# A change to a kernel

A Trainium2 kernel in raw Bass. Each change is traced through the code before it is run; then its result is given, and at the end why.

## The inputs

From the reference program:

~~~python
D_MODEL = 1024
BATCH = 1
SEQ = 512
DEPTH = 2
EPS = 1e-6
DA_HEADS = 8
DA_QK_DIM = 64
DA_V_DIM = 2 * DA_QK_DIM
DA_WIDTH = DA_HEADS * DA_V_DIM
Q_BLOCK = 128
ML_HEADS = 4
ML_QK_DIM = 128
ML_V_DIM = 256
ML_WIDTH = ML_HEADS * ML_V_DIM
ML_CHUNK = 128
CONV_WIDTH = 4
SG_GROUPS = 8
SG_CHUNK = 128
SG_WIDTH = 2 * D_MODEL
SG_GROUP_DIM = SG_WIDTH // SG_GROUPS
EVEN_SIZES = (
    DA_HEADS * 2 * DA_QK_DIM,
    DA_HEADS * 2 * DA_QK_DIM,
    DA_WIDTH,
    DA_WIDTH,
    2 * ML_HEADS * ML_QK_DIM,
    ML_WIDTH,
    ML_HEADS,
    ML_HEADS,
    ML_WIDTH,
    ML_WIDTH,
)
EVEN_IN = sum(EVEN_SIZES)
ODD_SIZES = (SG_WIDTH, SG_WIDTH, SG_WIDTH)
ODD_IN = sum(ODD_SIZES)
DEPTH_2 = 1
N_META = 16
CONV_WIDTH_2 = 3
D_CONV = D_MODEL
CONV_GROUPS = 16
SB_HEAD_DIM = 64
SB_HEADS = 16
D_ATTN = SB_HEADS * SB_HEAD_DIM
N_BRANCH = 2
D_IN = 3 * D_CONV + 3 * D_ATTN + N_BRANCH * D_MODEL
D_FF = 2816
RMS_EPS = 1e-6
_drawn_inputs = setup_inputs
def setup_inputs(seed=0):
    out = dict(first_inputs(seed))
    for name, value in second_inputs(seed + 1).items():
        if name != "x":
            out[name + "_2"] = value
    return out
def setup_inputs(seed=0):
    import zlib
    import numpy as np
    out = dict(_drawn_inputs(seed))
    spreads = {}
    factors = {'l0_b_igate': 64.0,
     'l0_conv_b': 3.16,
     'l0_lambda_q2': 5.565,
     'l0_lambda_k2': 27.493,
     'b_gate_2': 8.0,
     'l0_lambda_q1': 64.0,
     'l0_lambda_k1': 64.0}
    for name, (base, spread) in spreads.items():
        noise = np.random.default_rng([zlib.crc32(name.encode()), seed]).standard_normal(out[name].shape)
        drawn = base * np.exp(spread * noise) if base else spread * noise
        out[name] = __import__('jax').numpy.asarray(drawn.astype(out[name].dtype))
    for name, factor in factors.items():
        out[name] = (out[name] * factor).astype(out[name].dtype)
    return out
~~~

## The kernel

This version passes the check below. Parts that the changes do not touch are left out, as marked.

~~~python
import math
from contextlib import ExitStack
import concourse.bass as bass
from concourse import mybir
ALU = mybir.AluOpType
ACT = mybir.ActivationFunctionType
F32 = mybir.dt.float32
F32R = mybir.dt.float32r
BF16 = mybir.dt.bfloat16
AX_X = mybir.AxisListType.X
P = 128
EPS = 1e-6
# ... lines 13 to 41 left out
):
    _, T, D = x.shape
    KD = D // P
    NT = T // P
    NM = meta_tokens_2.shape[0]
    TF = NM + T
    MA = 4
    A0 = NM - MA
# ... lines 50 to 58 left out
    SG = l1_w_spatial.shape[0]
# ... lines 60 to 90 left out
        for name, src in rows:
# ... lines 92 to 95 left out
    with ExitStack() as ctx:
        def sem(name):
            return ctx.enter_context(nc.semaphore(name))
        def sems(stage, names):
            return {n: sem(f"{stage}_{n}") for n in names.split()}
# ... lines 101 to 116 left out
        ident = sb(const, "ident", [P, P])
        ones = sb(const, "ones", [P, P])
# ... lines 119 to 165 left out
        acc = sb(w_, "acc", [P, TF])
        sq = sb(w_, "sq", [P, 2, TF])
        dg_hi = sb(w_, "dg_hi", [P, NT, P], F32R)
        dg_lo = sb(w_, "dg_lo", [P, NT, P], F32R)
        rbs = sb(w_, "rbs", [P, TF])
        xn = sb(w_, "xn", [P, 2, TF])
# ... lines 172 to 234 left out
        wsp = sb(b_, "wsp", [P, SG, P])
        brow = sb(b_, "brow", [1, SG, P])
        w_ = again(W, NORM_BYTES)
        wspT = sb(w_, "wspT", [P, SG, P])
        bsp = sb(w_, "bsp", [P, SG, P])
# ... lines 240 to 293 left out
        zz = bank("zz", 2)
        tt = bank("tt")
        oo = bank("oo")
        aux = bank("aux")
        rb = bank("rb")
        banks = [pj[:, 0, :], pj[:, 1, :], zz[:, 0, :], zz[:, 1, :], tt[:, 0, :], oo[:, 0, :], aux[:, 0, :], rb[:, 0, :]]
        x_in = [sem(f"x_in{t}") for t in range(NT)]
        raw_in = [sem(f"raw_in{s}") for s in range(NSLOT)]
        hi_done = sem("hi_done")
        lo_done = sem("lo_done")
        tile_done = sem("tile_done")
# ... lines 305 to 311 stand in the diff
        ML = sems("mlstm", "conv_in conv silu_t qk v vturned vtok kturned ktok rows spread dmask enm products weights "
                           "update state den num tanh_o h square sums mean power diag spread_r tanh_z zs y yhi "
                           "ylo")
        SV = sems("spatial", "loaded masked turned half gelu sums mean power")
        SU = sems("gating", "gelu tanh z scaled mixed y yhi ylo")
        MX = sems("mix", "half q k v b c x g conv vturned vtok z log w a turned probsT pv o ychi yclo pc "
                         "meta_step ahi alo pa mhi mlo meta")
        GATE_STEP = {name: i + 1 for i, name in enumerate("f log rows weights turned columns".split())}
        LAM_STEP = {name: i + 1 for i, name in enumerate("dots products exp lam".split())}
        META_STEP = {name: i + 1 for i, name in enumerate(
            "even scores logs weights probs turned probsT values out".split())}
        FF = sems("ffn", "half u conv gelu y yhi ylo sum turned copied")
# ... lines 324 to 327 left out
        MZ = MO + D
        MIX_COLS = (3 * D, 4 * D, 5 * D, 0, D, 2 * D, 6 * D, 7 * D)
        HALF = [slice(0, TA // 2), slice(TA // 2, TA)]
# ... lines 331 to 340 stand in the diff
        def column(name, k=0):
            r, at = col[name]
            return cols[r][:, bass.ds(at + k, 1)]
        block = ctx.enter_context(nc.Block())
        @block.sync
        def _(sp):
            for t in range(NT):
                sp.dma_start(xt[:, t, :], x[0, t * P:(t + 1) * P, :]).then_inc(x_in[t], 16)
            def fetch(n, it, per, src):
                slot, _ = weight_slot(n, it, per)
                sp.wait_ge(lo_done, n + per * it + 1)
                sp.dma_start(raw[:, slot], src).then_inc(raw_in[slot], 16)
            fetch(G_0, 0, 0, weight_tile(l0_w_in, MG))
            with sp.Fori(0, HD) as i:
                for b, c in enumerate(DIFF_COLS):
# ... lines 356 to 391 left out
            for k in range(KD):
                sp.wait_ge(FF["copied"], k + 1)
# ... lines 394 to 397 left out
        def _(pool):
# ... lines 399 to 411 left out
            pool.affine_select(out=mask_meta[:], in_=mask_meta[:], compare_op=ALU.is_ge, fill=MASKED, base=A0 - 1,
                               pattern=[[-1, NM]], channel_multiplier=1).then_inc(S["consts"], 1)
            for r in (1, 2):
                for name, src in ROWS[r]:
                    a = col[name][1]
                    pool.dma_start(vrow[a:a + src.shape[0], r, :], src).then_inc(S["rows_in"], 16)
            pool.dma_start(mt[:, :], meta_tokens_2).then_inc(S["meta_in"], 16)
            def power(mean, done, n, meta=0):
                pool.wait_ge(mean, n)
# ... lines 421 to 426 stand in the diff
                power(DA["mean"], DA["power"], i + 1)
# ... lines 428 to 433 stand in the diff
            pool.dma_start(brow[:], l1_b_spatial.rearrange("(a g) t -> a g t", a=1)).then_inc(SV["loaded"], 16)
# ... lines 435 to 443 stand in the diff
            link = Chain(act, act_chain)
            def split(n, it=0, per=0):
                slot, turn = weight_slot(n, it, per)
# ... lines 447 to 449 left out
            def finished(n, it=0, per=0):
                act.wait_ge(tile_done, n + per * it + NSLOT + 1)
            def squares(q, c0, c1, ready):
# ... lines 453 to 462 stand in the diff
                if meta:
                    act.activation(rbs[:, NM - meta:NM], aux[:, 0, 16:16 + meta], ACT.Copy, scale=scale)
                act.activation(rbs[:, NM:TF], rb[:, 0, :], ACT.Copy, scale=scale).then_inc(N["copied"], 1)
            def round_x(r, c0, c1):
                for k in range(KD):
                    act.wait_ge(N["scaled"], KD * r + k + 1)
                    act.activation(x_hi[:, k, c0:c1], xn[:, k % 2, c0:c1], ACT.Copy).then_inc(N["rounded"], 1)
            for name, src in ROWS[0]:
                a = col[name][1]
                act.dma_start(vrow[a:a + src.shape[0], 0, :], src).then_inc(S["first_in"], 16)
            for j, v in enumerate((l0_lambda_q1, l0_lambda_k1, l0_lambda_q2, l0_lambda_k2)):
                act.dma_start(lamv[:, j, :], v.rearrange("(a d) -> a d", a=1)).then_inc(S["first_in"], 16)
            for j, v in enumerate((l0_b_igate, l0_b_fgate)):
                act.dma_start(bif[:, j:j + 1], v.rearrange("(d a) -> d a", a=1)).then_inc(S["first_in"], 16)
# ... lines 477 to 483 stand in the diff
            split(G_0 + AHEAD)
            finished(G_0)
            act.activation(gate[:], pj[0:2 * HM, 0, :], ACT.Copy).then_inc(G["copied"], 1)
            act.wait_ge(G["copied"], 1)
# ... lines 488 to 510 left out
            def head(hd, par, proj=True, prev=True, prev2=True):
                for b in range(4):
# ... lines 513 to 518 left out
                    if b == 2 and prev2:
                        act.wait_ge(DA["pv"], (hd - 1) * NT)
                        act.activation(osq[:], oo[:, 0, :], ACT.Square).then_inc(DA["square"], 1)
# ... lines 522 to 556 left out
            def ml_head(hd, tail=True):
# ... lines 558 to 581 left out
                act.wait_ge(ML["spread"], hd * 3 + 3)
# ... lines 583 to 587 left out
                act.activation(m_enm[:], oo[:, 0, :], ACT.Exp, scale=-1.0).then_inc(ML["enm"], 1)
# ... lines 589 to 608 left out
            def project(tile0, q, rounds):
                with act.Fori(0, rounds) as i:
                    for f in range(2):
                        for b in range(2):
                            split(tile0 + 2 * f + b + AHEAD, i, 4)
                        finished(tile0 + 2 * f + 1, i, 4)
                        act.wait_ge(N["added"], i * 2 + (added(q) + f))
                        act.activation(sq[:, f, NM:TF], pj[:, f, :], ACT.Square).then_inc(N["squared"], 1)
# ... lines 617 to 625 stand in the diff
                for b in range(2):
                    if b == 0:
                        act.wait_ge(SV["half"], i * 2 + (c // 2 + 1))
                    else:
                        finished(V_0 + c + 1, i, 4)
                    act.activation(gv[:, bass.ds(i * 4 + c, 2), 2 * b:2 * b + 2, :].rearrange("p f t n -> p t f n"),
                                   pj[:, b, :].rearrange("p (t f n) -> p t f n", t=2, f=2),
                                   ACT.Gelu_apprx_tanh).then_inc(SV["gelu"], 1)
# ... lines 634 to 649 left out
            uz(0, 0, 0, prev=False)
            uz(1, 0, 2)
            with act.Fori(1, KD) as i:
                uz(i * 2, i, 0)
# ... lines 654 to 660 stand in the diff
            def logs(pr, e):
                n = NM + (e % NT + 1) * P
                z = zz[:].rearrange("p b n -> p (b n)")[:, 512 - NM:512 - NM + n]
# ... lines 664 to 669 left out
            def weights(pr, e):
                n, j = NM + (e % NT + 1) * P, pr * 8 + e
                act.wait_ge(MX["w"], j + 1)
                need(act, MX["turned"], j)
# ... lines 674 to 754 left out
            for f in range(KD):
                split(W_0 + f + AHEAD)
                for hf in range(2):
# ... lines 758 to 763 left out
                    if f >= 2 and hf == 0:
                        act.wait_ge(N["added"], added(5) + f)
                    ins = act.activation(sq[:, f % 2, sl], pj[:, hf, 0:HN], ACT.Square)
                    ins.then_inc(N["squared"] if hf else MX["meta"], 1)
# ... lines 768 to 808 left out
            for j, m in enumerate(DOWN_ORDER):
                act.wait_ge(FF["sum"], j + 1)
                if j >= 2:
                    act.wait_ge(N["added"], added(7) + j)
                act.activation(sq[:, j % 2, NM:TF], banks[m], ACT.Square).then_inc(N["squared"], 1)
            spread(7)
            for k in range(KD):
                act.wait_ge(FF["turned"], k + 1)
                act.activation(ob[:, :, k * P:(k + 1) * P], pj[:, k % 2, :].rearrange("p (t n) -> p t n", t=NT),
                               ACT.Copy).then_inc(FF["copied"], 1)
        @block.tensor
        def _(pe):
# ... lines 821 to 838 left out
            for t in range(NT):
                pe.wait_ge(x_in[t], 16)
                for k in range(KD):
                    ins = pe.transpose(banks[k][:, t * P:(t + 1) * P], xt[:, t, k * P:(k + 1) * P], ident[:])
                    if t == NT - 1:
                        ins.then_inc(S["turned"], 1)
            pe.wait_ge(S["copied"], 1)
            pe.wait_ge(S["meta_in"], 16)
            for k in range(KD):
                ins = pe.transpose(pj[:, 0, k * NM:(k + 1) * NM], mt[:, k * P:(k + 1) * P], ident[0:NM, 0:NM])
            ins.then_inc(S["turned"], 1)
            pe.wait_ge(S["first_in"], 16 * N_FIRST_LOADS)
            pe.wait_ge(S["rows_in"], 16 * N_ROW_LOADS)
            pe.wait_ge(S["copied"], KD)
            for r, n in enumerate(nrows):
                ins = pe.transpose(pj[:, 1, r * P:r * P + n], vrow[0:n, r, :], ident[0:n, 0:n])
            ins.then_inc(S["turned"], 1)
            def norm_sums(q, meta=0):
                pe.wait_ge(N["added"], added(q) + KD + 1)
                for t in range(NT):
                    ins = pe.matmul(aux[:, 0, t:t + 1], acc[:, NM + t * P:NM + (t + 1) * P], ones[:, 0:1],
                                    start=(t == 0), stop=(t == NT - 1 and not meta), skip_group_check=True)
                if meta:
# ... lines 862 to 879 stand in the diff
                pe.wait_ge(diag, 2 * n)
                pe.matmul(rb[:, 0, :], ones_r[:], lo[:], start=False, stop=True).then_inc(done, 1)
            def norm_spread(q, meta=0):
                if meta:
                    pe.wait_ge(N["diag"], 2 * q + 1)
                    pe.matmul(aux[:, 0, 16:16 + meta], ones[0:meta, :], dgm[0:meta, 0:meta], start=True, stop=True)
                spread_rows(dg_hi, dg_lo, N["diag"], q + 1, N["spread"])
            norm_sums(0)
            norm_spread(0)
            pe.wait_ge(S["lam_step"], LAM_STEP["dots"])
            pe.matmul(aux[:, 0, 8:10], ones[0:1, :], lamd[:], start=True, stop=True).then_inc(S["lam_step"], 1)
            def abreast(ready, products):
                pe.wait_ge(lo_done, products[-1][0] + NSLOT + 1)
                for k in range(KD):
                    ready(k)
                    for n, dst, hi, lo, tok, done in products:
# ... lines 896 to 901 left out
            pe.wait_ge(S["copied"], KD + 2)
# ... lines 903 to 915 left out
            def scores(hd, qt, par):
# ... lines 917 to 922 left out
                for c in range(2):
                    r = slice(c * QD, (c + 1) * QD)
                    ins = pe.matmul(zz[:, c, 0:n], qT[r, par, qt * P:n], kT[r, par, 0:n], start=False, stop=True,
                                    skip_group_check=True)
                ins.then_inc(DA["scores"], 1)
            def turn_probs(hd, qt):
# ... lines 929 to 933 left out
                ins.then_inc(DA["turned"], 1)
# ... lines 935 to 945 left out
            def head(hd, par, proj=True, prev=True, prev2=True):
                for b in range(4):
# ... lines 948 to 960 left out
                    if proj and (b or prev):
                        if b == 0:
                            need(pe, DA["v"], hd)
                        elif b == 1:
                            if prev:
                                pe.wait_ge(DA["zs"], hd)
                            else:
                                pe.wait_ge(G["copied"], 1)
# ... lines 969 to 976 left out
                    if b == 2 and prev2:
                        pe.wait_ge(DA["square"], hd - 1)
                        pe.wait_ge(G["step"], GATE_STEP["columns"])
# ... lines 980 to 1005 left out
            def ml_head(hd, tail=True):
# ... lines 1007 to 1027 left out
                pe.matmul(tt[:, 0, :], m_sel[:], r_iw[:], start=True, stop=True).then_inc(ML["spread"], 1)
                pe.matmul(oo[:, 0, :], m_sel[:], r_mt[:], start=True, stop=True).then_inc(ML["spread"], 1)
                pe.matmul(zz[:, 0, :], m_sel[:], r_nm[:], start=True, stop=True)
                for c in range(NT):
                    ins = pe.matmul(zz[:, 0, c * P:(c + 1) * P], ident_b[:], mask_ge[:], start=False, stop=(c == NT - 1),
                                    skip_group_check=True)
                ins.then_inc(ML["spread"], 1)
# ... lines 1035 to 1081 left out
            def project(tile0, q, banks_free, hi, lo, ready, middle=None):
                def run(i, first):
                    for f in range(2):
                        for b in range(2):
# ... lines 1086 to 1088 left out
                            elif b == 0:
                                pe.wait_ge(N["taken"], i * 2 + (KD * (q // 2) + f - 1))
# ... lines 1091 to 1095 left out
                with pe.Fori(1, KD // 2) as i:
                    run(i, False)
            project(O_0, 1, lambda f: pe.wait_ge(ML["zs"], 2 * HM), y_hi, y_lo,
                    lambda k: pe.wait_ge(DA["ylo"], HD) if k < KD else pe.wait_ge(ML["ylo"], k - KD + 1),
# ... lines 1100 to 1114 stand in the diff
                pe.wait_ge(N["squared"], 3 * KD)
                for k in range(KD):
                    pe.wait_ge(N["split"], KD + k + 1)
                    for t in range(NT):
                        dst = pj[:, t // 2, (t % 2) * 2 * P:(t % 2 + 1) * 2 * P]
                        tok = slice(NM + t * P, NM + (t + 1) * P)
                        pe.matmul(dst, x_hi[:, k, tok], w_hi[:, slot:slot + 2, k, :], start=(k == 0 and t % 2 == 0),
                                  stop=False, skip_group_check=True)
                        pe.matmul(dst, x_lo[:, k, tok], w_hi[:, slot:slot + 2, k, :], start=False, stop=False,
                                  skip_group_check=True)
                        ins = pe.matmul(dst, x_hi[:, k, tok], w_lo[:, slot:slot + 2, k, :], start=False,
                                        stop=(k == KD - 1), skip_group_check=True)
                        if t == 1 and k == KD - 1:
                            ins.then_inc(SV["half"], 1)
                ins.then_inc(tile_done, 2)
            def v_unit(c, i):
# ... lines 1131 to 1133 left out
                for t in range(NT):
                    dst = pj[:, t // 2, (t % 2) * 2 * P:(t % 2 + 1) * 2 * P]
                    tok = slice(NM + t * P, NM + (t + 1) * P)
                    if t % 2 == 0:
                        pe.wait_ge(SV["gelu"], i * 4 + (c - 1 + t // 2))
                    for k in range(KD):
                        pe.matmul(dst, x_hi[:, k, tok], w_hi[:, slot:slot + 2, k, :], start=(k == 0), stop=False)
                        pe.matmul(dst, x_lo[:, k, tok], w_hi[:, slot:slot + 2, k, :], start=False, stop=False)
                        ins = pe.matmul(dst, x_hi[:, k, tok], w_lo[:, slot:slot + 2, k, :], start=False,
                                        stop=(k == KD - 1))
                    if t == 1:
                        ins.then_inc(SV["half"], 1)
                ins.then_inc(tile_done, 2)
            v_first()
            v_unit(2, 0)
# ... lines 1149 to 1154 stand in the diff
                else:
                    pe.wait_ge(SU["gelu"], f)
                product(U_0 + c, i, 4, pj[:, (U_0 + c) % 2, :], xh, xl)
                if not first:
                    pe.wait_ge(SU["z"], f)
                product(U_0 + c + 1, i, 4, pj[:, (U_0 + c + 1) % 2, :], xh, xl)
                pe.wait_ge(SU["scaled"], f + 1)
                for t in range(NT):
                    ins = pe.matmul(zz[:, c // 2, t * P:(t + 1) * P], gvs[:, c // 2, t, :], wspT[:, bass.ds(i, 1), :],
# ... lines 1164 to 1168 left out
                uz(i * 2, i, 0)
                uz(i * 2 + 1, i, 2)
            project(R_0, 3, lambda f: pe.wait_ge(SU["z" if f == (U_0 + 1) % 2 else "gelu"], 2 * KD), s_hi, s_lo,
# ... lines 1172 to 1178 stand in the diff
                    for hf in range(2):
                        free(hf)
                    toks = [slice(at + hf * width, at + (hf + 1) * width) for hf in range(2)]
# ... lines 1182 to 1186 left out
                for hf in range(2):
# ... lines 1188 to 1191 left out
                    dst = pj[:, hf, 0:width]
                    for k in range(KD):
                        pe.matmul(dst, w_hi[:, slot, k, :], hi[:, k, tok], start=(k == 0), stop=False)
# ... lines 1195 to 1197 left out
            def item_scores(pr, e, par):
# ... lines 1199 to 1206 left out
                pe.matmul(zz[:, 1, 0:(qt + 1) * P], s_q[r, par, q0:q0 + P], s_k[r, par, NM:NM + (qt + 1) * P],
                          start=False, stop=True, skip_group_check=True).then_inc(MX["z"], 1)
            def turn_item(pr, e):
# ... lines 1210 to 1215 left out
                ins.then_inc(MX["turned"], 1)
            def item_values(pr, e, par):
                j, c, qt = pr * 8 + e, e // NT, e % NT
                r = slice(c * QD, (c + 1) * QD)
                dst = oo[r, 0, qt * P:(qt + 1) * P]
# ... lines 1221 to 1226 left out
                pe.matmul(dst, s_vmp[:, par, r], s_aTm[:], start=False, stop=True).then_inc(MX["pv"], 1)
# ... lines 1228 to 1319 left out
            for f in range(KD):
                def free(hf):
                    if f == 0:
                        pe.wait_ge(MX["pa"], 3 * KD - 2 + hf)
                    elif hf == 0:
                        pe.wait_ge(MX["meta"], f)
                    else:
                        pe.wait_ge(N["squared"], 5 * KD + f)
                halves(W_0 + f, 0, 0, MX["half"], m_hi, m_lo, 0, HN, free,
# ... lines 1329 to 1335 stand in the diff
                    pe.wait_ge(FF["u"], f * 2 + (hf - 1))
                if first and c == 0:
                    abreast(lambda k: pe.wait_ge(N["split"], 3 * KD + k + 1),
                            [(F_0, pj[:, 0, 0:HN], x_hi, x_lo, slice(A0, A0 + HN), FF["half"]),
                             (F_0, pj[:, 1, 0:HN], x_hi, x_lo, slice(A0 + HN, TF), tile_done),
                             (F_0 + 1, zz[:, 0, :], x_hi, x_lo, real, tile_done)])
                    return
                halves(F_0 + c, i, 4, FF["half"], x_hi, x_lo, A0, HN, free)
                if not first:
                    pe.wait_ge(FF["y"], f - 1)
                product(F_0 + c + 1, i, 4, zz[:, c // 2, :], xh, xl)
# ... lines 1347 to 1374 left out
            for k in range(KD):
                pe.wait_ge(N["residual"], 3 * KD + k + 1)
                if k >= 2:
                    pe.wait_ge(FF["copied"], k - 1)
                for t in range(NT):
                    ins = pe.transpose(pj[:, k % 2, t * P:(t + 1) * P], h[:, k, NM + t * P:NM + (t + 1) * P], ident[:])
                ins.then_inc(FF["turned"], 1)
        @block.vector
        def _(dve):
            link = Chain(dve, dve_chain)
            dve.sem_inc(lo_done, NSLOT)
            link(dve.memset(ones[:], 1.0))
            dve.tensor_copy(ones_r[:], ones[:])
            dve.memset(half[:], -0.5).then_inc(S["ones"], 1)
# ... lines 1389 to 1393 left out
            def add_squares(q, k, c0, c1):
                dve.wait_ge(N["squared"], k + KD * q + 1)
                dve.wait_ge(N["added"], k + (added(q) + 1))
# ... lines 1397 to 1406 stand in the diff
                dve.wait_ge(N["power"], q + 1)
                if meta:
                    dve.tensor_scalar(dgm[0:meta, 0:meta], ident[0:meta, 0:meta], rstd[0:meta, NT:NT + 1], None,
                                      ALU.mult)
                diagonals(dg_hi, dg_lo, N["diag"])
            def diagonals(hi, lo, done):
                link(dve.tensor_copy(rs_hi[:], rstd[:, 0:NT]))
                link(dve.tensor_tensor(rs_lo[:], rstd[:, 0:NT], rs_hi[:].bitcast(F32), ALU.subtract))
                for dst, r in ((hi, rs_hi), (lo, rs_lo)):
# ... lines 1416 to 1427 stand in the diff
                rest_x(r, KD - 1, c0, c1)
            def rest_x(r, k, c0, c1):
                dve.wait_ge(N["rounded"], KD * r + k + 1)
# ... lines 1431 to 1439 stand in the diff
            dve.memset(acc[:], 0.0).then_inc(N["added"], 1)
            for k in range(KD):
                dve.wait_ge(S["turned"], k + 1)
                dve.tensor_copy(h[:, k, NM:TF], banks[k]).then_inc(S["copied"], 1)
# ... lines 1444 to 1446 left out
            dve.wait_ge(S["turned"], KD + 1)
            dve.tensor_copy(h[:, :, 0:NM], pj[:, 0, 0:KD * NM].rearrange("p (k t) -> p k t", k=KD)).then_inc(S["copied"], 1)
            dve.wait_ge(S["turned"], KD + 2)
            for r, n in enumerate(nrows):
                ins = dve.tensor_copy(cols[r][:], pj[:, 1, r * P:r * P + n])
            ins.then_inc(S["copied"], 1)
            for j in range(2):
                link(dve.tensor_tensor(lamp[:, j, :], lamv[:, 2 * j, :], lamv[:, 2 * j + 1, :], ALU.mult))
            dve.tensor_reduce(lamd[:], lamp[:], AX_X, ALU.add).then_inc(S["lam_step"], 1)
# ... lines 1456 to 1458 left out
            dve.wait_ge(S["copied"], KD + 2)
# ... lines 1460 to 1470 left out
            def gate_steps(b):
                if b == 0:
                    dve.wait_ge(G["copied"], 1)
                    dve.tensor_scalar(gi[:], gate[0:HM, :], bif[:, 0:1], None, ALU.add)
                    dve.wait_ge(G["moved_f"], 16)
                    dve.tensor_scalar(gf[:], gf[:], bif[:, 1:2], None, ALU.add).then_inc(G["step"], 1)
                if b == 2:
# ... lines 1478 to 1490 left out
                    dve.tensor_tensor(g_mt[:], gb[:], gm[:], ALU.add).then_inc(G["step"], 1)
            def gate_columns():
# ... lines 1493 to 1501 left out
                dve.wait_ge(G["step"], GATE_STEP["turned"])
# ... lines 1503 to 1521 left out
            def copy_turned(hd, qt):
                j = hd * NT + qt
                dve.wait_ge(DA["turned"], j + 1)
                need(dve, DA["pv"], j)
                dve.tensor_copy(paT[:, 0:qt + 1, :].rearrange("p a b -> p (a b)"),
                                tt[:, 0, 0:(qt + 1) * P]).then_inc(DA["probsT"], 1)
            def head(hd, par, proj=True, prev=True, prev2=True):
                for b in range(4):
                    if b == 3 and prev2:
                        dve.wait_ge(DA["power"], hd - 1)
# ... lines 1532 to 1548 left out
                    if b == 2 and prev2:
                        dve.wait_ge(DA["square"], hd - 1)
                        dve.tensor_copy(o_sb[:], oo[:, 0, :]).then_inc(DA["o"], 1)
                        dve.wait_ge(DA["sums"], hd - 1)
                        dve.tensor_scalar(ms[:, 0:NT], aux[:, 0, 0:NT], 1.0 / P, EPS, ALU.mult,
                                          ALU.add).then_inc(DA["mean"], 1)
                    if b == 3 and prev2:
                        dve.wait_ge(DA["spread"], hd - 1)
# ... lines 1557 to 1562 left out
                    if b == 3 and proj:
# ... lines 1564 to 1566 left out
                        dve.tensor_copy(vtok[:, par].rearrange("p a b -> p (a b)"), aux[:, 0, :]).then_inc(DA["vtok"], 1)
# ... lines 1568 to 1608 left out
            def ml_head(hd, tail=True):
# ... lines 1610 to 1612 left out
                dve.tensor_tensor(m_sel[:], ident[0:GROWS, bass.ds(hd, 1)].to_broadcast([GROWS, P]),
                                  ident[0:GROWS, bass.ds(hd + 32, 1)].to_broadcast([GROWS, P]),
                                  ALU.add).then_inc(ML["rows"], 1)
# ... lines 1616 to 1628 left out
                dve.wait_ge(ML["spread"], hd * 3 + 1)
# ... lines 1630 to 1644 left out
                for v, src in enumerate((rb, aux)):
                    dve.wait_ge(ML["vturned"], hd * 2 + (v + 1))
                    dve.tensor_copy(m_v[:, :, v * P:(v + 1) * P],
                                    src[:, 0, :].rearrange("p (c n) -> p c n", c=NT)).then_inc(ML["vtok"], 1)
# ... lines 1649 to 1676 left out
                dve.tensor_scalar(ms[:, 0:NT], aux[:, 0, 0:NT], 0.25 / (2 * P), EPS, ALU.mult,
                                  ALU.add).then_inc(ML["mean"], 1)
            def ml_diagonals(hd):
                dve.wait_ge(ML["power"], hd + 1)
# ... lines 1681 to 1689 left out
            def project(tile0, q, rounds):
                dve.memset(acc[:], 0.0).then_inc(N["added"], 1)
                with dve.Fori(0, rounds) as i:
                    for f in range(2):
                        for b in range(2):
                            split(tile0 + 2 * f + b + AHEAD, i, 4)
                        dve.wait_ge(N["squared"], i * 2 + (KD * q + f + 1))
                        dve.wait_ge(N["added"], i * 2 + (added(q) + f + 1))
                        dve.tensor_tensor(acc[:, NM:TF], acc[:, NM:TF], sq[:, f, NM:TF], ALU.add).then_inc(N["added"], 1)
            project(O_0, 1, KD // 2)
            mean_squares(1)
# ... lines 1701 to 1711 stand in the diff
                    dve.wait_ge(SV["gelu"], i * 4 + (c + b + 1))
                    for t in (2 * b, 2 * b + 1):
                        v = gv[:, bass.ds(i * 4 + c, 2), t, :]
# ... lines 1715 to 1718 left out
                ins.then_inc(SV["sums"], 1)
                dve.wait_ge(SV["sums"], i * 2 + (c // 2 + 1))
                split(V_0 + c + 1 + AHEAD, i, 4)
            with dve.Fori(0, KD // 2) as i:
                v_unit(0, i)
                v_unit(2, i)
            dve.wait_ge(SV["sums"], KD)
# ... lines 1726 to 1731 stand in the diff
                                  ALU.subtract).then_inc(SU["ylo"], 1)
            def uz(f, i, c, prev=True):
                split(U_0 + c + AHEAD, i, 4)
                if prev:
                    rest_y(f - 1)
                dve.tensor_tensor(gvs[:, c // 2], gv[:, bass.ds(f, 1), :, :].rearrange("p a t n -> p (a t) n"),
                                  rstd[:, 0:NT].unsqueeze(2).to_broadcast([P, NT, P]), ALU.mult).then_inc(SU["scaled"], 1)
                split(U_0 + c + 1 + AHEAD, i, 4)
                dve.wait_ge(SU["tanh"], f + 1)
                dve.scalar_tensor_tensor(zt[:], zt[:], 1.0, pj[:, (U_0 + c + 1) % 2, :], ALU.add,
# ... lines 1742 to 1745 left out
                link(dve.scalar_tensor_tensor(
                    vb[:].rearrange("p (t n) -> p t n", t=NT), zz[:, c // 2, :].rearrange("p (t n) -> p t n", t=NT),
# ... lines 1748 to 1773 left out
            def copy_turned(pr, e):
                j, qt = pr * 8 + e, e % NT
                dve.wait_ge(MX["turned"], j + 1)
                need(dve, MX["pv"], j)
                dve.tensor_copy(s_aTm[:], rb[0:NM, 0, 0:P])
                dve.tensor_copy(s_aT[:, 0:qt + 1, :].rearrange("p a b -> p (a b)"),
                                tt[:, 0, 0:(qt + 1) * P]).then_inc(MX["probsT"], 1)
            def copy_o(pr):
                dve.wait_ge(MX["pv"], pr * 8 + 8)
                dve.tensor_copy(oT[:, bass.ds(pr, 1), MA:TA], oo[:, 0:1, :]).then_inc(MX["o"], 1)
            def gated(g, f, hf, done):
                dve.scalar_tensor_tensor(gates[:, g, f, HALF[hf]], gates[:, g, f, HALF[hf]], 1.0, pj[:, hf, 0:HN],
                                         ALU.add, ALU.mult).then_inc(done, 1)
            def meta_queries(t):
# ... lines 1788 to 1797 left out
                if t == 3:
                    dve.wait_ge(MX["meta_step"], META_STEP["turned"])
                    dve.tensor_copy(s_mT[:], aux[0:NM, 0, 0:HS * MA]).then_inc(MX["meta_step"], 1)
# ... lines 1801 to 1804 left out
            def pair(p, par, kind="in", prev=True, prev2=True):
                for t in range(8):
# ... lines 1807 to 1834 left out
                    if t == 3:
# ... lines 1836 to 1840 left out
                        dve.tensor_copy(s_vt[:, par].rearrange("p a b -> p (a b)"), aux[:, 0, :]).then_inc(MX["vtok"], 1)
# ... lines 1842 to 1887 left out
            for f in range(KD):
# ... lines 1889 to 1898 left out
                dve.tensor_tensor(gates[:, 1, f, :], gates[:, 1, f, :], gates[:, 0, f, :], ALU.add).then_inc(MX["pa"], 1)
            rest_merged(KD - 1)
            dve.memset(acc[:], 0.0).then_inc(N["added"], 1)
# ... lines 1902 to 1908 left out
            def up(f, i, c, first=False):
# ... lines 1910 to 1916 left out
                src, w = taps(0)
                link(dve.tensor_scalar(f_c[:, par, :], src, w, None, ALU.mult))
                for j in range(1, KW2):
                    src, w = taps(j)
# ... lines 1921 to 1952 left out
            dve.memset(acc[:], 0.0).then_inc(N["added"], 1)
            for j, m in enumerate(DOWN_ORDER):
                if j < 2:
                    dve.wait_ge(N["squared"], KD * 7 + j + 1)
# ... lines 1957 to 1984 left out
~~~

## The check

Each version is built for the chip and then run in the instruction-level simulator with its race detector on. The run must end, and the outputs must be finite and agree with the reference within bounds. A version can fail by a data race, a semaphore race, a deadlock, NaN or inf, wrong values, a read of memory that it has not written, or a refusal by the build. The simulator fills memory that was never written with NaN and refuses most reads of bytes that still belong to an earlier tile. The race detector takes semaphore waits and drains, with what follows from them, as order. Queue order serves between TensorE's matmuls and transposes, except in the row-tile case below; on another engine it does not order a compute instruction's write after an earlier compute instruction's read, whatever the distance. It also counts as data races, when nothing orders them, two engines on one PSUM bank and 32-partition quadrant, reads included; two matmuls from different row tiles of one tiling mode into one bank and quadrant; and two Pool instructions in which different Q7 cores both read or both write the same 16 partitions, the cores being counted from each operand's start partition. A wait on an engine's compute instruction covers its earlier compute instructions. Most reads of SBUF or PSUM bytes last written under another tensor's name are refused, padding included.

## Change 1, to the kernel above

~~~diff
--- before.py
+++ after.py
@@ -305,7 +305,7 @@
         act_chain = sem("act_chain")
         dve_chain = sem("dve_chain")
         S = sems("setup", "rows_in first_in meta_in zeros consts ones turned copied lam_step")
-        N = sems("norm", "squared taken added columns summed mean power diag spread copied scaled rounded split residual")
+        N = sems("norm", "squared taken added summed mean power diag spread copied scaled rounded split residual")
         G = sems("gates", "copied moved_f step")
         DA = sems("diff", "qk v vturned vtok tanh zs scores nmax exp probs turned probsT pv square o sums mean power "
                           "diag spread y yhi ylo")
@@ -331,10 +331,9 @@
         FULL = [slice(0, TF // 2), slice(TF // 2, TF)]
         HN, FN = TA // 2, TF // 2
         ROUND_O = ((), (), (), (), (), (0, 1), (2, 3), (4, 5, 6))
-        DIRECT = (2, 4, 6)
-        ADDED = (0, 1, 3, 5, 7)
+        COPIED = (4, 5, 6, 7)
         def added(q):
-            return (KD + 1) * ADDED.index(q)
+            return (KD + 1) * q
         DOWN_ORDER = [KD - 2, KD - 1] + list(range(KD - 2))
         def weight_tile(w, c, r0=0):
             return w[r0:r0 + KD * P, bass.ds(c, P)].rearrange("(k p) n -> p k n", p=P)
@@ -421,6 +420,12 @@
                 if meta:
                     pool.tensor_tensor(rstd[0:meta, NT:NT + 1], ms[0:meta, NT:NT + 1], half[0:meta, 0:1], ALU.pow)
                 pool.tensor_tensor(rstd[:, 0:NT], ms[:, 0:NT], half[:, 0:NT], ALU.pow).then_inc(done, 1)
+            def sum_squares(q, c0):
+                pool.memset(acc[:], 0.0).then_inc(N["added"], 1)
+                for k in range(KD):
+                    pool.wait_ge(N["squared"], KD * q + k + 1)
+                    pool.wait_ge(N["added"], added(q) + k + 1)
+                    pool.tensor_tensor(acc[:, c0:TF], acc[:, c0:TF], sq[:, k % 2, c0:TF], ALU.add).then_inc(N["added"], 1)
             pool.wait_ge(S["ones"], 1)
             power(N["mean"], N["power"], 1)
             with pool.Fori(0, HD) as i:
@@ -428,6 +433,8 @@
             with pool.Fori(0, HM) as i:
                 power(ML["mean"], ML["power"], i + 1)
             power(N["mean"], N["power"], 2)
+            sum_squares(2, NM)
+            power(N["mean"], N["power"], 3)
             pool.wait_ge(ML["ylo"], 2 * HM)
             pool.wait_ge(N["summed"], 2)
             pool.dma_start(wsp[:], l1_w_spatial.rearrange("g t s -> t g s")).then_inc(SV["loaded"], 16)
@@ -435,9 +442,10 @@
             pool.wait_ge(SV["loaded"], 32)
             pool.affine_select(out=wsp[:], in_=wsp[:], compare_op=ALU.is_ge, fill=0.0, base=0,
                                pattern=[[0, SG], [-1, P]], channel_multiplier=1).then_inc(SV["masked"], 1)
-            power(N["mean"], N["power"], 3)
             power(SV["mean"], SV["power"], 1)
             for q, meta in ((3, 0), (4, NM), (5, MA), (6, MA), (7, 0)):
+                if q in (4, 6):
+                    sum_squares(q, 0 if q == 4 else A0)
                 power(N["mean"], N["power"], q + 1, meta)
         @block.scalar
         def _(act):
@@ -453,10 +461,7 @@
                 for k in range(KD):
                     act.wait_ge(*ready(k))
                     if k >= 2:
-                        if q in DIRECT:
-                            act.wait_ge(N["columns"], KD * DIRECT.index(q) + k - 1)
-                        else:
-                            act.wait_ge(N["added"], added(q) + k)
+                        act.wait_ge(N["added"], added(q) + k)
                     act.activation(sq[:, k % 2, c0:c1], h[:, k, c0:c1], ACT.Square).then_inc(N["squared"], 1)
             def spread(q, meta=0, scale=1.0):
                 act.wait_ge(N["spread"], q + 1)
@@ -477,7 +482,6 @@
             squares(0, NM, TF, lambda k: (S["copied"], k + 1))
             for n in range(AHEAD):
                 split(n)
-            spread(0)
             round_x(0, NM, TF)
             act.wait_ge(S["lam_step"], LAM_STEP["products"])
             act.activation(lame[:], aux[:, 0, 8:10], ACT.Exp).then_inc(S["lam_step"], 1)
@@ -617,9 +621,7 @@
                         act.activation(ybuf[:, bass.ds(i * 2 + f, 1), NM:TF], pj[:, f:f + 1, :],
                                        ACT.Copy).then_inc(N["taken"], 1)
             project(O_0, 1, KD // 2)
-            spread(1)
             squares(2, NM, TF, lambda k: (N["residual"], k + 1))
-            spread(2)
             round_x(1, NM, TF)
             def v_unit(c, i):
                 split(V_0 + c + AHEAD, i, 4)
@@ -654,7 +656,6 @@
                 uz(i * 2 + 1, i, 2)
             round_y(2 * KD - 1)
             project(R_0, 3, KD // 2)
-            spread(3)
             squares(4, 0, TF, lambda k: (N["residual"], KD + k + 1))
             spread(4, NM)
             round_x(2, 0, TF)
@@ -862,18 +863,6 @@
                     ins = pe.matmul(aux[0:meta, 0, NT:NT + 1], acc[:, NM - meta:NM], ones[:, 0:1],
                                     start=False, stop=True, skip_group_check=True)
                 ins.then_inc(N["summed"], 1)
-            def block_sums(q, meta=0):
-                for k in range(KD):
-                    pe.wait_ge(N["squared"], KD * q + k + 1)
-                    for t in range(NT):
-                        ins = pe.matmul(aux[:, 0, t:t + 1], sq[:, k % 2, NM + t * P:NM + (t + 1) * P], ones[:, 0:1],
-                                        start=(k == 0 and t == 0), stop=(k == KD - 1 and t == NT - 1 and not meta),
-                                        skip_group_check=True)
-                    if meta:
-                        ins = pe.matmul(aux[0:meta, 0, NT:NT + 1], sq[:, k % 2, NM - meta:NM], ones[:, 0:1],
-                                        start=False, stop=(k == KD - 1), skip_group_check=True)
-                    ins.then_inc(N["columns"], 1)
-                pe.wait_ge(N["columns"], KD * (DIRECT.index(q) + 1))
             def spread_rows(hi, lo, diag, n, done):
                 pe.wait_ge(diag, 2 * n - 1)
                 pe.matmul(rb[:, 0, :], ones_r[:], hi[:], start=True, stop=False)
@@ -1100,15 +1089,8 @@
                     middle=lambda: ml_spread(HM - 1))
             norm_sums(1)
             norm_spread(1)
-            block_sums(2)
+            norm_sums(2)
             norm_spread(2)
-            pe.wait_ge(SV["masked"], 1)
-            for g in range(SG):
-                ins = pe.transpose(zz[:, g // NT, (g % NT) * P:(g % NT + 1) * P], wsp[:, g, :], ident[:])
-            ins.then_inc(SV["turned"], 1)
-            for b, dst in enumerate((tt, oo)):
-                ins = pe.matmul(dst[:, 0, :], ones[0:1, :], brow[:, b * NT:(b + 1) * NT, :], start=True, stop=True)
-            ins.then_inc(SV["turned"], 1)
             def v_first():
                 slot, _ = weight_slot(V_0, 0, 0)
                 pe.wait_ge(lo_done, V_0 + NSLOT + 2)
@@ -1149,6 +1131,13 @@
             with pe.Fori(1, KD // 2) as i:
                 v_unit(0, i)
                 v_unit(2, i)
+            pe.wait_ge(SV["masked"], 1)
+            for g in range(SG):
+                ins = pe.transpose(zz[:, g // NT, (g % NT) * P:(g % NT + 1) * P], wsp[:, g, :], ident[:])
+            ins.then_inc(SV["turned"], 1)
+            for b, dst in enumerate((tt, oo)):
+                ins = pe.matmul(dst[:, 0, :], ones[0:1, :], brow[:, b * NT:(b + 1) * NT, :], start=True, stop=True)
+            ins.then_inc(SV["turned"], 1)
             def uz(f, i, c, first=False):
                 if first:
                     pe.wait_ge(SV["gelu"], 2 * KD)
@@ -1172,7 +1161,7 @@
                     lambda k: pe.wait_ge(SU["ylo"], k + 1))
             norm_sums(3)
             norm_spread(3)
-            block_sums(4, NM)
+            norm_sums(4, NM)
             norm_spread(4, NM)
             def halves(n, it, per, half_done, hi, lo, at, width, free, ready=None, middle=None):
                 if ready:
@@ -1329,7 +1318,7 @@
                        ready=None if f else (lambda k: pe.wait_ge(MX["mlo"], k + 1)))
             norm_sums(5, MA)
             norm_spread(5, MA)
-            block_sums(6, MA)
+            norm_sums(6, MA)
             norm_spread(6, MA)
             def up(f, i, c, first=False):
                 def free(hf):
@@ -1397,10 +1386,7 @@
                 dve.tensor_tensor(acc[:, c0:c1], acc[:, c0:c1], sq[:, k % 2, c0:c1],
                                   ALU.add).then_inc(N["added"], 1)
             def mean_squares(q, meta=0, scale=1.0 / D):
-                if q not in DIRECT:
-                    dve.wait_ge(N["summed"], ADDED.index(q) + 1)
-                else:
-                    dve.wait_ge(N["columns"], KD * (DIRECT.index(q) + 1))
+                dve.wait_ge(N["summed"], q + 1)
                 if meta:
                     dve.tensor_scalar(ms[0:meta, NT:NT + 1], aux[0:meta, 0, NT:NT + 1], scale, EPS, ALU.mult, ALU.add)
                 dve.tensor_scalar(ms[:, 0:NT], aux[:, 0, 0:NT], scale, EPS, ALU.mult, ALU.add).then_inc(N["mean"], 1)
@@ -1416,12 +1402,18 @@
                     dve.tensor_tensor(dst[:], ident[:].unsqueeze(1).to_broadcast([P, NT, P]),
                                       r[:].bitcast(F32).unsqueeze(2).to_broadcast([P, NT, P]),
                                       ALU.mult).then_inc(done, 1)
+            def inverse(q, c0, c1):
+                if q in COPIED:
+                    dve.wait_ge(N["copied"], COPIED.index(q) + 1)
+                    return rbs[:, c0:c1]
+                dve.wait_ge(N["spread"], q + 1)
+                return rb[:, 0, :]
             def scale_x(q, r, name, c0, c1):
-                dve.wait_ge(N["copied"], q + 1)
+                r_rms = inverse(q, c0, c1)
                 for k in range(KD):
                     if k >= 2:
                         dve.wait_ge(N["split"], KD * r + k - 1)
-                    dve.scalar_tensor_tensor(xn[:, k % 2, c0:c1], h[:, k, c0:c1], column(name, k), rbs[:, c0:c1],
+                    dve.scalar_tensor_tensor(xn[:, k % 2, c0:c1], h[:, k, c0:c1], column(name, k), r_rms,
                                              ALU.mult, ALU.mult).then_inc(N["scaled"], 1)
                     if k >= 1:
                         rest_x(r, k - 1, c0, c1)
@@ -1431,9 +1423,11 @@
                 dve.tensor_tensor(x_lo[:, k, c0:c1], xn[:, k % 2, c0:c1], x_hi[:, k, c0:c1].bitcast(F32),
                                   ALU.subtract).then_inc(N["split"], 1)
             def residual(q, r, name, c0, c1, src=lambda k: ybuf[:, k, NM:TF]):
-                dve.wait_ge(N["copied"], q + 1)
+                r_rms = inverse(q, c0, c1)
+                if q not in COPIED:
+                    dve.wait_ge(N["taken"], KD * (q // 2 + 1))
                 for k in range(KD):
-                    link(dve.scalar_tensor_tensor(xn[:, k % 2, c0:c1], src(k), column(name, k), rbs[:, c0:c1],
+                    link(dve.scalar_tensor_tensor(xn[:, k % 2, c0:c1], src(k), column(name, k), r_rms,
                                                   ALU.mult, ALU.mult))
                     dve.tensor_tensor(h[:, k, c0:c1], h[:, k, c0:c1], xn[:, k % 2, c0:c1],
                                       ALU.add).then_inc(N["residual"], 1)
@@ -1701,11 +1695,6 @@
             residual(1, 0, "post0", NM, TF)
             mean_squares(2)
             scale_x(2, 1, "pre1", NM, TF)
-            dve.wait_ge(SV["turned"], 1)
-            dve.tensor_copy(wspT[:].rearrange("p g t -> p (g t)"), zz[:].rearrange("p b n -> p (b n)"))
-            dve.wait_ge(SV["turned"], 2)
-            dve.tensor_copy(bsp[:, 0:NT, :].rearrange("p g t -> p (g t)"), tt[:, 0, :])
-            dve.tensor_copy(bsp[:, NT:SG, :].rearrange("p g t -> p (g t)"), oo[:, 0, :])
             def v_unit(c, i):
                 split(V_0 + c + AHEAD, i, 4)
                 for b in range(2):
@@ -1726,6 +1715,11 @@
             link(dve.tensor_reduce(vsum[:], vss[:], AX_X, ALU.add))
             dve.tensor_scalar(ms[:, 0:NT], vsum[:], 1.0 / (2 * D), EPS, ALU.mult, ALU.add).then_inc(SV["mean"], 1)
             dve.wait_ge(SV["power"], 1)
+            dve.wait_ge(SV["turned"], 1)
+            dve.tensor_copy(wspT[:].rearrange("p g t -> p (g t)"), zz[:].rearrange("p b n -> p (b n)"))
+            dve.wait_ge(SV["turned"], 2)
+            dve.tensor_copy(bsp[:, 0:NT, :].rearrange("p g t -> p (g t)"), tt[:, 0, :])
+            dve.tensor_copy(bsp[:, NT:SG, :].rearrange("p g t -> p (g t)"), oo[:, 0, :])
             def rest_y(f):
                 dve.wait_ge(SU["yhi"], f + 1)
                 dve.tensor_tensor(s_lo[:, bass.ds(f, 1), :], yb[:].unsqueeze(1), s_hi[:, bass.ds(f, 1), :].bitcast(F32),
~~~

### Trace

1. Hunks in order.
- a. Semaphore `N["columns"]` is dropped.
- b. `DIRECT` and `ADDED` go; `COPIED = (4, 5, 6, 7)`; `added(q)` becomes `9*q` (KD = 8).
- c. New Pool `sum_squares`: memset of `acc`, adds of `sq` slots; waits `N["squared"]`, `N["added"]`.
- d. Pool: `sum_squares(2, NM)` and `power(..., 3)` move ahead of the `wsp`/`brow` loads.
- e. Pool: `sum_squares` for q = 4 (c0 = 0) and q = 6 (c0 = A0 = 12).
- f. ACT `squares` always waits on `N["added"]`.
- g. ACT `spread(0..3)` are removed, with their `N["spread"]` waits and `N["copied"]` increments.
- h. PE `block_sums` is replaced by `norm_sums` for q = 2, 4, 6.
- i. PE `wsp` transposes (`zz`) and bias matmuls (`tt`, `oo`) move after the v loop.
- j. DVE `mean_squares` waits `N["summed"] >= q+1`; `inverse` reads PSUM `rb` for q < 4; `residual` gains an `N["taken"]` wait.
- k. DVE copies into `wspT` and `bsp` move after `SV["power"]`.

2. Counts on `N["added"]`. Each q gives one memset plus 8 adds, so 9. With all eight q counted, q starts at 9q. `norm_sums(2)` waits 18+9 = 27, reached by Pool's last add. Pool trip k=0 waits added >= 19 (own memset), k=7 waits >= 26. DVE `project` q=3 waits `i*2 + 27 + f + 1`, that is 28 first, after its memset. q=5 uses 45, q=7 uses 63. The counts agree, provided that increments from Pool and DVE come in order.

3. Does Pool's memset for q=2 follow q=1's increments and PE's read of `acc`? It sits behind `pool.wait_ge(N["mean"], 2)` in `power`. That mean follows `N["summed"] >= 2`, the completion of `norm_sums(1)`, which waited added >= 18. A semaphore wait orders it. For q=4 the wait is mean >= 4 (after `norm_sums(3)`); for q=6, mean >= 6. Closed.

4. DVE's memsets after Pool's adds. The q=3 memset in `project` comes after DVE's `mean_squares(2)`, which waits summed >= 3, so after `norm_sums(2)` read `acc` and after added = 27. q=5 and q=7 follow summed >= 5 and >= 7 in the same way. `N["summed"]` now rises once per q, matching `q + 1`.

5. Slots of `sq`. ACT `squares(2)` k=0,1 write slots 0,1 after `N["residual"] >= k+1`, long after the q=1 adds. k=2 waits added >= 20: memset plus add k=0, which read slot 0. k=7 waits 25: add k=5 read slot 1. ACT `project` q=3 waits `i*2 + 27 + f`: f=0 waits 27, all Pool adds done. The W loop has no wait for f<2, but it follows `spread(4)`, behind spread 5, power 5, mean 5, summed 5 and added 45. The down loop likewise follows q=6's spread. No overwrite is open.

6. `aux` and `rb` banks. `norm_sums(2)` writes `aux` columns 0:4 after added 27, which follows squared, residual, and so DVE's `mean_squares(1)` read. For q=6, the earlier ACT `spread(5)` read of `aux[:, 0, 16:20]` precedes ACT `squares(6)`, whose increments cover it. `rb` is now read by DVE directly. After `scale_x(0)`, later writers of `rb` are in left-out PE code, but PE's products wait `N["split"]` from `rest_x`, issued after the reads. `norm_spread(2)` rewrites `rb` after diag 5, which DVE issues after `residual(1)`. `norm_spread(3)` waits diag 7, after `scale_x(2)`. `norm_spread(4)` follows `residual(3)`. Each `scalar_tensor_tensor` has one PSUM tensor input for q=0,2 and, with `ybuf` in SBUF, for q=1,3; width 512 equals `NM:TF`. Legal.

7. `N["taken"]`: q=1 waits 8, q=3 waits 16, matching 8 copies per `project`. This replaces the cover `N["copied"]` gave. `N["copied"]` now rises for q=4..7 only: values 1..4 match `COPIED.index(q) + 1`.

8. ACT `round_x(0)` without `spread(0)`: waits `N["scaled"]`, unchanged. ACT's `lame` read of `aux[:, 0, 8:10]` follows the PE lam matmul, which follows `norm_spread(0)` and thereby DVE's `aux` read. No bank clash.

9. Pool hazards on neighbours. `power`'s `tensor_tensor` reads `ms`, `half` and writes `rstd`; the memset follows with no wait but on another tensor. All operands start at partition 0, so each core keeps its own 16 partitions. The adds are chained by `N["added"]`. The memset to the first add is ordered by wait 19. In `power` with meta, both instructions start at partition 0 as well. `power(3)` waits mean 3, after everything in `sum_squares`. No cross-core pair is added.

10. Deadlock on Pool order? `sum_squares(2)` needs squared 17..24, needing residual, needing spread 2, power 2: given before. `power(3)` needs mean 3 from summed 3: PE reaches `norm_sums(2)` without `SV["masked"]` now. Then loads, mask, `power(SV)`. PE waits masked after the v loop; Pool gives it before waiting `SV["mean"]`. DVE waits `SV["power"]`, then `SV["turned"]`. No cycle.

11. Aliased storage. `wspT` and `bsp` are allocated after `w_ = again(W, NORM_BYTES)`, so they overlay region W past the norm tiles; `acc` lies among the norm tiles and is not overlaid by these names. The helper's body is left out. The copies land later than before, still after all layer-0 use. `wsp` and `brow` loads are delayed by `power(3)`; `wsp` lives in `b_`. Does it now have to survive the v loop, and does `gv` share its bytes? The allocation lines are left out; `gv` was written in the v loop after the transposes before. The printed lines show no overlap.

12. First readers of `wspT` and `bsp`. PE `uz` reads `wspT` after `pe.wait_ge(SU["scaled"], f + 1)`, incremented by DVE's `gvs` write, issued after the copies; a wait on an engine's compute instruction covers its earlier compute instructions. That same wait orders PE's write to `zz[:, c // 2]` after DVE's read of `zz`. `bsp` is read by DVE itself in left-out lines, after waits such as `SU["tanh"]` and several intervening instructions; `link` and the `SU["scaled"]` chain through PE cover the copies, since the `vb` read of `zz` needs the PE matmul that waited on scaled.

13. The moved PE writes to `zz`, `tt`, `oo`: last readers are in layer 0, ordered long before by split waits. Bias matmuls have K=1 at partition 0, in separate banks from the transposes. ACT's gelu reads `pj` only. DVE's `gvs` read of `rstd` stays behind `SV["power"]`. Pool's `power(SV)` write of `rstd` follows `SV["mean"]`, after DVE's diagonals read.

14. Weighing. Counts agree, every removed wait is replaced, and no cycle appears. The riskiest new accesses are Pool's memset of `acc`, closed by `pool.wait_ge(mean, n)` in the preceding `power`, and DVE's direct reads of `rb`, closed by `pe.wait_ge(diag, 2 * n - 1)`. A residual doubt remains over `wsp` and `brow` living through the v loop, decided by left-out allocation lines. The forecast is a pass.

Verdict before the run: it passes the check (chance of passing: 66 in 100).

### Result

The version passed the check.

## Why change 1 passed

A near version failed with a data race:

~~~text
RaceCondition: Single-core race (core 0)
READ(ybuf_101) without proper synchronization with prior op WRITE(ybuf_101) which is Activation instruction #333, but this READ is only synchronized with Activation instructions through #332.
Prior Instruction I-1597 : ACT Activation out=[dt.float32@ybuf_101_set:R[Activation_tmp_1595][[4224, 128], [1, 512]]] in=[dt.float32@pj_set+512:[[1024, 128], [1, 512]], 0, 1, 0] func=ActivationFunctionType.Copy  update:S[norm_taken]++1
[cut]
~~~

From that version to this one:

~~~diff
--- before.py
+++ after.py
@@ -1425,4 +1425,6 @@
             def residual(q, r, name, c0, c1, src=lambda k: ybuf[:, k, NM:TF]):
                 r_rms = inverse(q, c0, c1)
+                if q not in COPIED:
+                    dve.wait_ge(N["taken"], KD * (q // 2 + 1))
                 for k in range(KD):
                     link(dve.scalar_tensor_tensor(xn[:, k % 2, c0:c1], src(k), column(name, k), r_rms,
~~~

The weak place is DVE's read of `ybuf` in `residual` for q = 1 and q = 3. ACT's `project` issues, per `f`, a Square into `sq` (`N["squared"]`) and then a Copy into `ybuf` (`N["taken"]`).

In the original kernel `residual` waited on `N["copied"]`, raised by ACT's `spread(q)` after those copies. The change removes `spread(0)` to `spread(3)` and waits on `N["spread"]` instead. That chain (squared, added, summed, mean, power, diag, spread) reaches ACT only up to the last Square, one instruction before the last Copy.

The deciding rule is the check's: a wait on an engine's compute instruction covers that engine's earlier compute instructions, so it does not reach a later one. The Trainium skill, "Trainium Architecture — The Big Picture", agrees that engines synchronize only through semaphores.

The near version's message fits. The write is ACT #333, a Copy from `pj_set+512` (`f` = 1) into `ybuf_101` that updates `norm_taken`, and the read is synchronized only through #332, likely the Square. The reader is cut off; it is likely `residual`'s `scalar_tensor_tensor`, likely at q = 1.

`dve.wait_ge(N["taken"], KD * (q // 2 + 1))` closes the gap: 8 for q = 1 and 16 for q = 3, with 4 rounds × 2 copies per `project`. Behaviour on the chip: not run.

The trace in hindsight. Step 7 decided it: thresholds 8 and 16 are right, and it saw that the wait replaces the cover of `N["copied"]`. It did not name `ybuf` or the last Copy, and step 14 ranked `acc` and `rb` as riskier. The counts of steps 2, 5, 6 and 10 (19, 26, 27, 28; 20, 25; 5, 7; 17..24) recount correctly. Resting on left-out lines: step 6 (writers of `rb` after `scale_x(0)`, the place of `spread(5)`), step 11 (`again`, allocations), step 12 (readers of `bsp`) and step 13 (last layer-0 readers). The pass settles, for the simulator only, the doubt over `wsp` and `brow` surviving the v loop.

To carry over. When a change removes an instruction whose semaphore a consumer waited on, list every earlier write on that engine that the wait also covered. Then check that the replacement chain reaches the last of those writes, not an instruction issued before it.
